# A change to a kernel

A Trainium2 kernel in raw Bass. Each change is traced through the code before it is run; then its result is given, and at the end why.

## The inputs

From the reference program:

~~~python
D_MODEL = 1024
BATCH = 1
SEQ = 1024
DEPTH = 1
HEAD_DIM = 64
RWKV_HEADS = 8
RWKV_WIDTH = RWKV_HEADS * HEAD_DIM
DECAY_LORA = 32
AAA_LORA = 32
ATTN_HEADS = 8
ATTN_WIDTH = ATTN_HEADS * HEAD_DIM
MIX_WIDTH = RWKV_WIDTH + ATTN_WIDTH
Q_RANK = 256
KV_RANK = 128
IDX_HEADS = 4
IDX_DIM = 64
TOPK_MAX = 256
Q_BLOCK = 128
NORM_EPS = 1e-6
LN_EPS = 1e-5
GN_EPS = 64e-5
SHIFT_SIZES = [RWKV_WIDTH, RWKV_WIDTH, RWKV_WIDTH, DECAY_LORA, AAA_LORA]
SHIFT_COLS = sum(SHIFT_SIZES)
IN_SIZES = [SHIFT_COLS, RWKV_WIDTH, Q_RANK, KV_RANK, IDX_DIM, IDX_HEADS, ATTN_WIDTH]
IN_COLS = sum(IN_SIZES)
SHIFT_SPLITS = np.cumsum(SHIFT_SIZES)[:-1].tolist()
IN_SPLITS = np.cumsum(IN_SIZES)[:-1].tolist()
DEPTH_2 = 2
MLA_HEADS = 4
QK_NOPE = 128
QK_ROPE = 64
V_HEAD = 128
Q_RANK_2 = 384
KV_RANK_2 = 256
ROPE_THETA = 10000.0
HG_HEADS = 4
HG_KEY = 128
HG_VAL = 128
HG_CHUNK = 64
MLA_WIDTH = MLA_HEADS * V_HEAD
HG_WIDTH = HG_HEADS * HG_VAL
HG_FDIM = HG_HEADS * HG_KEY
DENSE_FF = 2816
def setup_inputs(seed=0):
    out = dict(first_inputs(seed))
    for name, value in second_inputs(seed + 1).items():
        if name != "x":
            out[name + "_2"] = value
    return out
def setup_inputs(seed=0):
    import zlib
    import numpy as np
    out = dict(_drawn_inputs(seed))
    spreads = {}
    factors = {'k_k': 3.022,
     'kv_norm_g': 3.813,
     'kidx_g': 3.337,
     'kidx_b': 4.185,
     'q_a_norm_2': 4.445,
     'kv_a_norm_2': 3.872,
     'hg_lower_bounds_2': 6.107,
     'hg_out_norm_2': 4.143,
     'ffn_norm_2': 2.842}
    for name, (base, spread) in spreads.items():
        noise = np.random.default_rng([zlib.crc32(name.encode()), seed]).standard_normal(out[name].shape)
        drawn = base * np.exp(spread * noise) if base else spread * noise
        out[name] = __import__('jax').numpy.asarray(drawn.astype(out[name].dtype))
    for name, factor in factors.items():
        out[name] = (out[name] * factor).astype(out[name].dtype)
    return out
~~~

## The kernel

This version passes the check below. Parts that the changes do not touch are left out, as marked.

~~~python
import math
from contextlib import ExitStack
import numpy as np
import concourse.bass as bass
from concourse import mybir
F32 = mybir.dt.float32
F32R = mybir.dt.float32r
I32 = mybir.dt.int32
U32 = mybir.dt.uint32
ALU = mybir.AluOpType
ACT = mybir.ActivationFunctionType
AX = mybir.AxisListType.X
T = 1024
D = 1024
P = 128
NT = T // P
KD = D // P
HALF = 512
NEG = -1.0e30
TAKEN = -3.0e38
CH = 64
NCH = T // CH
# ... lines 23 to 25 left out
SLOTS = 256
NEXP = 8
# ... lines 28 to 30 left out
NPASS = (2 * T - NEXP) // ROOM + NEXP
# ... lines 32 to 51 left out
    def __init__(self, eng, sem, base=0):
        self.eng, self.sem, self.base, self.n = eng, sem, base, 0
# ... lines 54 to 57 left out
class Core:
# ... lines 59 to 64 left out
    def settle(self, eng):
        eng.sem_inc(self.passed, 1)
# ... lines 67 to 70 left out
        o, _ = VEC[name]
# ... lines 72 to 78 left out
    def sem(self, name):
        s = self.nc.alloc_semaphore(f"{self.name}_{name}")
        self.sems.append(s)
        return s
# ... lines 83 to 93 left out
def pairs(eng, count, body, first=0):
    lo, hi = first // 2, count // 2
    if hi - lo > 1:
        with eng.Fori(lo, hi, 1) as i:
            for u in range(2):
                body(2 * i + u, u, i)
    else:
        for i in range(lo, hi):
            for u in range(2):
                body(2 * i + u, u, i)
    if count % 2 and count > first:
        body(count - 1, 0, count // 2)
def load_constants(core):
    nc, d = core.nc, core.dram
    st = Stage(core, "const")
# ... lines 109 to 111 left out
        def _(sp):
            sp.dma_start(core.cst[:, :], d["constants"]).then_inc(loaded, 16)
            sp.dma_start(core.vec[:, :], d["vectors"]).then_inc(loaded, 16)
            sp.wait_ge(loaded, 32)
    st.end()
def norm_transpose(core, name, x, xT, gain, source, out=None, room=None, router=None, moves=()):
    nc = core.nc
    st = Stage(core, name)
# ... lines 120 to 128 left out
    gain_in, summed, mean, root, inverse = (st.sem(x) for x in ("gain_in", "summed", "mean", "root", "inverse"))
    scaled, turned, rounded, placed = (st.sem(x) for x in ("scaled", "turned", "rounded", "placed"))
# ... lines 131 to 228 left out
def gemm_t(core, name, weights, count, kb, xT, dest, first=0, func=ACT.Copy):
    nc = core.nc
    st = Stage(core, name)
# ... lines 232 to 234 left out
    with nc.Block(name) as block:
        @block.sync
        def _(sp):
            def load(n, u):
                src = weights[first + n] if isinstance(n, int) else \
                    weights[bass.ds(n + first, 1)].rearrange("a p n -> p (a n)")
                sp.dma_start(w[:, u, :], src).then_inc(loaded[u], 16)
            for n in range(min(2, count)):
                load(n, n)
            def ahead(n, u, i):
                sp.wait_ge(product, n - 1)
                load(n, u)
            pairs(sp, count, ahead, first=2)
        @block.tensor
        def _(pe):
            def one(n, u, i):
                pe.wait_ge(loaded[u], (i + 1) * 16)
                pe.wait_ge(psum_free, n + 1)
                for k in range(kb):
                    for h in range(2):
                        last = nc.tensor.matmul(core.ps[:, 2 * u + h, :], w[:, u, k * P:(k + 1) * P],
                                                xT[:, k, h * HALF:(h + 1) * HALF], start=(k == 0), stop=(k == kb - 1))
                last.then_inc(product, 1)
            pairs(pe, count, one)
        @block.scalar
        def _(act):
            act.sem_inc(psum_free, 2)
            def one(n, u, i):
                act.wait_ge(product, n + 1)
                nc.scalar.activation(dest(n), core.ps[:, 2 * u:2 * u + 2, :].rearrange("p a n -> p (a n)"),
                                     func).then_inc(psum_free, 1)
            pairs(act, count, one)
    st.end()
def projections(core, name, weights, xT, segments):
    nc = core.nc
    st = Stage(core, name)
    raw = st.sb("raw", [P, 2, KD * P])
# ... lines 272 to 291 left out
    with nc.Block(name) as block:
        @block.sync
        def _(sp):
            def load(n, u):
                src = weights[n] if isinstance(n, int) else weights[bass.ds(n, 1)].rearrange("a p n -> p (a n)")
                sp.dma_start(raw[:, u, :], src).then_inc(loaded[u], 16)
            for n in range(min(2, total)):
                load(n, n)
            def ahead(n, u, i):
                sp.wait_ge(split, n - 1)
                load(n, u)
            pairs(sp, total, ahead, first=2)
# ... lines 304 to 345 left out
        def _(dve):
            def split_block(n, u):
                dve.wait_ge(rounded, n + 1)
                nc.vector.tensor_tensor(low[:, u, :], raw[:, u, :], high[:, u, :].bitcast(F32), ALU.subtract).then_inc(split, 1)
            pairs(dve, total, lambda n, u, i: split_block(n, u))
    st.end()
def rwkv_operands(core, big, small, decay_end, bonus, rate, cum):
    nc, d = core.nc, core.dram
    st = Stage(core, "operands")
# ... lines 355 to 367 left out
     bounded, inverse, spreaded, turned, unit, products, heads, removed, decayed, grown) = (
        st.sem(x) for x in ("loaded", "zeroed", "ones", "scaled", "step", "own_scaled", "own_step", "keyed", "squared", "lowrank", "lora",
                            "gates", "scanned", "eased", "keys", "lengths", "rooted", "bounded", "inverse", "spread", "turned", "unit",
                            "products", "heads", "removed", "decayed", "grown"))
    with nc.Block("operands") as block:
        @block.sync
        def _(sp):
            sp.dma_start(up[:, 0, :], d["w_up"]).then_inc(loaded, 16)
            sp.dma_start(up[:, 1, :], d["a_up"]).then_inc(loaded, 16)
            sp.wait_ge(loaded, 32)
        @block.gpsimd
        def _(pool):
            nc.gpsimd.memset(bonus[:, :, 0:1], 0.0).then_inc(zeroed, 1)
            for j in range(4):
                pool.wait_ge(eased, j + 1)
                pool.wait_ge(unit, j + 1)
                nc.gpsimd.tensor_tensor(A[:, j, :], A[:, j, :], KK[:, j, :], ALU.mult).then_inc(removed, 1)
# ... lines 385 to 439 left out
        def _(pe):
            pe.wait_ge(loaded, 32)
            pe.wait_ge(lowr, 2)
            for j in range(4):
                if j >= 2:
                    pe.wait_ge(gates, 2 * (j - 1))
                for h in range(2):
                    for m in range(2):
                        rows = slice(32 * m, 32 * m + 32)
# ... lines 449 to 539 left out
def rwkv_chunks(core, big, decay_end, moves):
    nc = core.nc
    st = Stage(core, "chunks")
# ... lines 543 to 558 left out
    q_ready, q_copied, upd_ready, updated = ([st.sem(f"{x}{g}") for g in range(2)] for x in ("q_ready", "q_copied", "upd_ready", "updated"))
# ... lines 560 to 579 left out
    with nc.Block("chunks") as block:
        @block.sync
        def _(sp):
            for to, source in moves:
                sp.dma_start(to, source).then_inc(fetched_beside, 16)
            sp.wait_ge(fetched_beside, 16 * len(moves))
# ... lines 586 to 611 left out
        def _(pe):
# ... lines 613 to 616 left out
            def body(p, n, m, u):
# ... lines 618 to 651 left out
                def products(b):
# ... lines 653 to 841 left out
    st = Stage(core, "rwkv_out")
# ... lines 843 to 852 left out
        st.sem(x) for x in ("loaded", "sums", "centred", "squared", "counted", "meanvar", "rooted", "inverse", "spread", "turned",
                            "scaled", "added", "up", "up_done", "latent_made", "latent_done", "absorbed", "absorb_done"))
    with nc.Block("rwkv_out") as block:
        @block.sync
        def _(sp):
            sp.dma_start(down[:, :, :], d["spill_down"][:, 0:2, :]).then_inc(loaded, 16)
            for n in range(4):
                sp.dma_start(w_uq[:, n, :], d["w_uq"][n]).then_inc(loaded, 16)
            sp.dma_start(latent_T, d["spill_down"][:, 2, :]).then_inc(loaded, 16)
            sp.dma_start(w_uk[:, :, :], d["w_uk"]).then_inc(loaded, 16)
            sp.dma_start(w_uv[:, :, :], d["w_uv"]).then_inc(loaded, 16)
            sp.wait_ge(loaded, 16 * 8)
# ... lines 865 to 978 left out
    st = Stage(core, name)
# ... lines 980 to 983 left out
    mean_ready, centred_done, squared, sums, meansq, rooted, inverse, spreaded, turned, d_link = (
        st.sem(x) for x in ("mean_ready", "centred", "squared", "sums", "meansq", "rooted", "inverse", "spread", "turned", "d_link"))
# ... lines 986 to 1016 left out
        def _(act):
            for i, g in enumerate(groups):
                if g[4]:
                    act.wait_ge(centred_done, 1)
                for b in g[0]:
                    nc.scalar.activation(sq[:, b, :], x[:, b, :], ACT.Square).then_inc(squared, 1)
            for i, g in enumerate(groups):
                act.wait_ge(meansq, i + 1)
                nc.scalar.activation(stat[:, 1, i, :], stat[:, 0, i, :], ACT.Sqrt).then_inc(rooted, 1)
                act.wait_ge(inverse, i + 1)
                nc.scalar.activation(spread[i], stat[:, 2, i, :].unsqueeze(2).to_broadcast([P, NT, P]), ACT.Copy).then_inc(spreaded, 1)
# ... lines 1028 to 1061 left out
    st = Stage(core, name)
    turned, free = st.sem("turned"), st.sem("free")
# ... lines 1064 to 1066 left out
        def _(pe):
            for n, g in enumerate(groups):
                if n >= 2:
                    pe.wait_ge(free, n - 1)
                for m, (_, src) in enumerate(g):
                    last = nc.tensor.transpose(core.ps[:, n % 2, m * P:(m + 1) * P], src, core.c("eye"))
                last.then_inc(turned, 1)
        @block.scalar
        def _(act):
            for n, g in enumerate(groups):
                act.wait_ge(turned, n + 1)
                for m, (dst, _) in enumerate(g):
                    last = nc.scalar.activation(dst, core.ps[:, n % 2, m * P:m * P + dst.shape[1]], ACT.Copy)
                last.then_inc(free, 1)
# ... lines 1081 to 1085 left out
def projections_and_keys(core, name, weights, first, xT, segments, idxT, keysT, weight, masks, relu, seen, order, buf):
    nc = core.nc
    st = Stage(core, name)
    raw = st.sb("raw", [P, 2, KD * P])
# ... lines 1090 to 1118 left out
    with nc.Block(name) as block:
        @block.sync
        def _(sp):
            for n in range(N):
                if n >= 2:
                    sp.wait_ge(split, n - 1)
                sp.dma_start(raw[:, n % 2, :], weights[first + n]).then_inc(loaded[n % 2], 16)
# ... lines 1126 to 1194 left out
        def _(pool):
            for n in range(N):
                u = n % 2
                pool.wait_ge(rounded, n + 1)
                if n >= 2:
                    pool.wait_ge(product, n - 1)
                if n >= 1 and spread(n) > spread(n - 1) + 1:
                    pool.wait_ge(compared, WIDE * (spread(n - 1) + 2))
                nc.gpsimd.tensor_tensor(low[:, u, :], raw[:, u, :], high[:, u, :].bitcast(F32), ALU.subtract).then_inc(split, 1)
        @block.vector
        def _(dve):
# ... lines 1206 to 1230 left out
            value = level[:, :].bitcast(F32)
# ... lines 1232 to 1274 left out
def attention(core, name, heads, scores, values, masks, scale, outT, fill=False, moves=()):
    nc = core.nc
    st = Stage(core, name)
    masked_s = st.sb("masked", [P, 2, T])
# ... lines 1279 to 1286 left out
    with nc.Block(name) as block:
# ... lines 1288 to 1290 left out
            def _(sp):
                for to, source in moves:
                    sp.dma_start(to, source).then_inc(moved, 16)
                sp.wait_ge(moved, 16 * len(moves))
        if fill:
            blank = st.sb("blank", [P, D])
            blanked, filled = st.sem("blanked"), st.sem("filled")
            @block.gpsimd
            def _(pool):
                nc.gpsimd.memset(blank[:, :], 0.0).then_inc(blanked, 1)
            @block.sync
            def _(sp):
                sp.wait_ge(blanked, 1)
                for j in range(NPASS):
                    sp.dma_start(core.dram["y_slot"][j * ROOM:(j + 1) * ROOM, :].rearrange("(b p) n -> p b n", b=3),
                                 blank[0:ROOM // 3, :].unsqueeze(1).to_broadcast([ROOM // 3, 3, D])).then_inc(filled, 16)
                sp.wait_ge(filled, 16 * NPASS)
# ... lines 1308 to 1384 left out
def pair_products(core, name, dst, units, gate=None, scale=1.0, rows=P):
    nc = core.nc
    st = Stage(core, name)
# ... lines 1388 to 1390 left out
        def _(pe):
            for n, parts in enumerate(units):
                if n >= 4:
                    pe.wait_ge(free, n - 3)
                for h in range(2):
                    for m, (w, x) in enumerate(parts):
                        last = nc.tensor.matmul(core.ps[0:rows, 2 * (n % 4) + h, :], w, x[:, h * HALF:(h + 1) * HALF],
                                                start=(m == 0), stop=(m == len(parts) - 1))
                last.then_inc(product, 1)
# ... lines 1400 to 1403 left out
            def _(act):
                for n in range(len(units)):
                    act.wait_ge(product, n + 1)
                    nc.scalar.activation(dst(n), ps(n), ACT.Copy, scale=scale).then_inc(free, 1)
        else:
            @block.vector
            def _(dve):
                for n in range(len(units)):
                    dve.wait_ge(product, n + 1)
                    nc.vector.tensor_tensor(dst(n), ps(n), gate(n), ALU.mult).then_inc(free, 1)
# ... lines 1414 to 1416 left out
    st = Stage(core, name)
# ... lines 1418 to 1420 left out
        def _(sp):
            for dst, src in moves:
                sp.dma_start(dst, src).then_inc(loaded, 16)
            sp.wait_ge(loaded, 16 * len(moves))
    st.end()
def product_and_norm(core, name, xT, weights, source, gain_row, normed, out=None, router=False):
    nc = core.nc
    st = Stage(core, name)
# ... lines 1429 to 1431 left out
    raw = st.sb("raw", [P, 2, HALF])
# ... lines 1433 to 1439 left out
    rows = None if out is None else st.sb("rows", [P, 2, D])
# ... lines 1441 to 1444 left out
    router_in, turned, copied, scored = (st.sem(n) for n in ("router_in", "turned", "copied", "scored"))
# ... lines 1446 to 1448 left out
    (xin, gain_in, rounded, split, used, product, added, summed, eased, mean, root, inverse, scaled, written) = (
        st.sem(n) for n in ("xin", "gain_in", "rounded", "split", "used", "product", "added", "summed", "eased", "mean", "root",
                            "inverse", "scaled", "written"))
# ... lines 1452 to 1594 left out
def lift_and_norm(core, name, w_q, w_k, w_v, down, queries, keys, values, key_rope, table, oT, gain, gated, sq):
    nc = core.nc
    st = Stage(core, name)
    units = [(w_k[n], (3, 4)) for n in range(4)] + [(w_q[n], (0, 1, 2)) for n in range(8)]
    U = len(units)
    raw = st.sb("raw", [P, 2, 3 * P])
# ... lines 1601 to 1616 left out
     v_made, v_placed, squared, sums, gated_done, meansq, rooted, inverse, spreaded, turned, normed) = (
        st.sem(x) for x in ("loaded_v", "rounded", "split", "x_rounded", "x_split", "product", "freed_a", "freed_d", "key_scaled",
                            "key_made", "key_placed", "v_rounded", "v_split", "v_made", "v_placed", "squared", "sums", "gated",
                            "meansq", "rooted", "inverse", "spread", "turned", "normed"))
    with nc.Block(name) as block:
        @block.sync
        def _(sp):
            for n in range(U):
                if n >= 2:
                    sp.wait_ge(split, n - 1)
                sp.dma_start(raw[:, n % 2, 0:size(n)], units[n][0]).then_inc(loaded[n % 2], 16)
                if n == 3:
                    sp.dma_start(raw_v[:, :, :], w_v.rearrange("(k p) n -> p k n", p=P)).then_inc(loaded_v, 16)
        @block.tensor
        def _(pe):
# ... lines 1632 to 1670 left out
            for b in range(NT):
# ... lines 1672 to 1675 left out
                rows = slice(b * P, (b + 1) * P)
# ... lines 1677 to 1684 left out
        def _(act):
            copy = nc.scalar.activation
            def round_unit(n):
# ... lines 1688 to 1690 left out
                copy(high[:, n % 2, 0:size(n)], raw[:, n % 2, 0:size(n)], ACT.Copy).then_inc(rounded, 1)
# ... lines 1692 to 1725 left out
        def _(dve):
            tt = nc.vector.tensor_tensor
            def split_unit(n):
                dve.wait_ge(rounded, n + 1)
                part = (slice(None), n % 2, slice(0, size(n)))
                tt(low[part], raw[part], high[part].bitcast(F32), ALU.subtract).then_inc(split, 1)
# ... lines 1732 to 1763 left out
def projections_and_norms(core, name, weights, xT, segments, down, room, z, gains, table=None):
    nc = core.nc
    st = Stage(core, name)
    raw = room[:, 0:2, :]
# ... lines 1768 to 1779 left out
    squared, pooled, sums, meansq, rooted, inverse, spreaded, turned = (
        st.sem(x) for x in ("squared", "pooled", "sums", "meansq", "rooted", "inverse", "spread", "turned"))
# ... lines 1782 to 1792 left out
    with nc.Block(name) as block:
        @block.sync
        def _(sp):
            def load(n, u):
                src = weights[n] if isinstance(n, int) else weights[bass.ds(n, 1)].rearrange("a p n -> p (a n)")
                sp.dma_start(raw[:, u, :], src).then_inc(loaded[u], 16)
            for u in range(2):
                sp.sem_inc(loaded[u], 16)
            if table is not None:
                sp.dma_start(room[:, 2, :].bitcast(I32), core.dram["positions"].to_broadcast([P, T])).then_inc(angles, 16)
            def ahead(n, u, i):
                sp.wait_ge(split, n - 1)
                load(n, u)
            pairs(sp, total, ahead, first=2)
        @block.tensor
        def _(pe):
            def one(n, u, seg, m, i):
                pe.wait_ge(split, n + 1)
                pe.wait_ge(psum_free, n + 1)
                core.settle(pe)
# ... lines 1813 to 1819 left out
            def behind(s):
# ... lines 1821 to 1833 left out
            blocks(pe, one, behind)
        @block.scalar
        def _(act):
            act.sem_inc(psum_free, 2)
            def round_block(n_loads, u):
                act.wait_ge(loaded[u], n_loads)
                nc.scalar.activation(high[:, u, :], raw[:, u, :], ACT.Copy).then_inc(rounded, 1)
            round_block(16, 0)
            def one(n, u, seg, m, i):
                if not isinstance(n, int) or n + 1 < total:
                    if not isinstance(n, int) or n >= 1:
# ... lines 1845 to 1849 left out
            def behind(s):
# ... lines 1851 to 1867 left out
            blocks(act, one, behind)
        @block.vector
        def _(dve):
            def split_block(n, u):
                dve.wait_ge(rounded, n + 1)
                nc.vector.tensor_tensor(low[:, u, :], raw[:, u, :], high[:, u, :].bitcast(F32), ALU.subtract).then_inc(split, 1)
# ... lines 1874 to 1890 left out
            first = segments[0][0] + 2
            summed = segments[0][0] + segments[1][0] + 2
# ... lines 1893 to 1896 left out
            pairs(dve, first, lambda n, u, i: split_block(n, u), first=2)
# ... lines 1898 to 1905 left out
            pairs(dve, summed, lambda n, u, i: split_block(n, u), first=first)
# ... lines 1907 to 1910 left out
            for n in range(summed, summed + 3):
# ... lines 1912 to 1915 left out
            for n in range(summed + 3, total):
# ... lines 1917 to 1923 left out
def inputs_and_gates(core, name, l, xT, weights, inputs, qk, z, small):
    nc = core.nc
    st = Stage(core, name)
    raw = st.sb("raw", [P, 2, HALF])
# ... lines 1928 to 1934 left out
        st.sem(x) for x in ("shifted", "exps", "sigmoids", "ready", "logs", "decayed", "d_link"))
    tiny = 2.0 ** -60
    with nc.Block(name) as block:
        @block.sync
        def _(sp):
            for k in range(KD):
                if k >= 2:
                    sp.wait_ge(split, k - 1)
                sp.dma_start(raw[:, k % 2, :], weights[k * P:(k + 1) * P, :]).then_inc(loaded[k % 2], 16)
        @block.tensor
        def _(pe):
            for k in range(KD):
                pe.wait_ge(split, k + 1)
                for b in range(NT):
                    c = slice(b * P, (b + 1) * P)
# ... lines 1950 to 1958 left out
        def _(act):
            def round_step(k):
# ... lines 1961 to 1963 left out
                nc.scalar.activation(high[:, k % 2, :], raw[:, k % 2, :], ACT.Copy).then_inc(rounded, 1)
# ... lines 1965 to 1981 left out
        def _(dve):
            link = Links(dve, d_link)
            tt, ts = nc.vector.tensor_tensor, nc.vector.tensor_scalar
            def split_step(k):
                dve.wait_ge(rounded, k + 1)
                tt(rest[:, k % 2, :], raw[:, k % 2, :], high[:, k % 2, :].bitcast(F32), ALU.subtract).then_inc(split, 1)
# ... lines 1988 to 2008 left out
                last = ts(z[:, j, :], z[:, j, :], low[:, 7, j:j + 1], low[:, 6, j:j + 1], ALU.mult, ALU.add)
            link(last)
            split_step(4)
            link(ts(wide(z), wide(z), 1e-30, None, ALU.max))
            split_step(5)
            ts(wide(small), wide(z), tiny, 1 / tiny, ALU.min, ALU.mult).then_inc(ready, 1)
            dve.wait_ge(ready, 1)
            ts(wide(z), wide(z), tiny, None, ALU.max).then_inc(ready, 1)
            split_step(6)
            split_step(7)
            dve.wait_ge(logs, 2)
            tt(wide(z), wide(z), wide(small), ALU.add).then_inc(decayed, 1)
            dve.wait_ge(decayed, 1)
            for b in range(NT):
                dve.wait_ge(product, b + 1)
                nc.vector.tensor_copy(inputs[:, b, :], core.ps[:, b, :])
    st.end()
def decay_rows(core, name, z, log_decays):
    nc = core.nc
    st = Stage(core, name)
    turned = st.sem("turned")
    with nc.Block(name) as block:
        @block.tensor
        def _(pe):
            for b in range(NT):
                for j in range(4):
                    last = nc.tensor.transpose(core.ps[:, b, j * P:(j + 1) * P], z[:, j, b * P:(b + 1) * P], core.c("eye"))
                last.then_inc(turned, 1)
        @block.scalar
        def _(act):
            for b in range(0, NT, 2):
                act.wait_ge(turned, b + 1)
                nc.scalar.activation(log_decays[:, b, :], core.ps[:, b, :], ACT.Copy)
        @block.vector
        def _(dve):
            for b in range(1, NT, 2):
                dve.wait_ge(turned, b + 1)
                nc.vector.tensor_copy(log_decays[:, b, :], core.ps[:, b, :])
    st.end()
def gated_chunks(core, name, qk, log_decays, inputs, oT):
    nc = core.nc
    st = Stage(core, name)
    H = 4
    decays = st.sb("decays", [P, 2, 2 * P])
    value = st.sb("value", [P, 2, HALF])
    span = st.sb("span", [P, 2, H, 8, CH])
    qs = st.sb("qs", [P, 2, H, 8, CH])
    ks = st.sb("ks", [P, 2, H, 8, CH])
    prod = st.sb("prod", [P, 2, 7, CH])
    attn = st.sb("attn", [P, 2, CH])
    kt = st.sb("kt", [P, 2, P])
# ... lines 2060 to 2066 stand in the diff
    half = lambda h: slice(64 * (h // 2), 64 * (h // 2) + 64)
    o_psum = ps[:, 6, 256:512].rearrange("p (h n) -> p h n", h=H)
    def skewed(eng, ahead, behind):
        def step(n, u, i):
            ahead(n, u, i)
            behind(n - 1, 1 - u, i - (1 - u))
        ahead(0, 0, 0)
        step(1, 1, 0)
# ... lines 2075 to 2097 stand in the diff
                    pool.wait_ge(s["blank"], 4)
                if not isinstance(n, int) or n >= 1:
                    pool.wait_ge(s["o_ready"], n)
                if not isinstance(n, int) or n >= 2:
                    pool.wait_ge(s["state_new"], n * H)
                core.settle(pool)
                nc.gpsimd.tensor_copy(ends[:, u, :], span[:, u, :, 6, CH - 1]).then_inc(s["ends"], 1)
                if not isinstance(n, int) or n >= 2:
                    pool.wait_ge(s["products"], n - 1)
                    core.settle(pool)
                for l in range(LEVELS):
                    last = nc.gpsimd.tensor_tensor(split(ks[:, u, :, l, :], l, 0), split(span[:, u, :, l, :], l, 0),
                                                   split(qk[:, 1, :, bass.ds(n * CH, CH)], l, 0), ALU.mult)
# ... lines 2111 to 2132 stand in the diff
                for h in (0, 2, 1, 3):
                    p0 = 64 * (h // 2)
                    last = mm(ps[:, h, :], decays[p0:p0 + 64, u, (h % 2) * P:(h % 2 + 1) * P], core.c("spans", p0, p0 + 64),
                              start=True, stop=True)
                last.then_inc(s["summed"], 1)
            def behind(n, u, i, sums=True):
                pe.wait_ge(s["q_ready"], n + 1)
                pe.wait_ge(s["k_ready"], n + 1)
                pe.wait_ge(s["raw"], 2 * (n + 1))
                core.settle(pe)
                for l in range(7):
                    for h in (0, 2, 1, 3):
                        last = mm(ps[half(h), 4 + h % 2, l * CH:(l + 1) * CH], ks[:, u, h, l, :], qs[:, u, h, l if l < 6 else 7, :],
                                  start=True, stop=True)
                last.then_inc(s["products"], 1)
                pe.wait_ge(s["k_end"], n + 1)
                if not isinstance(n, int) or n >= 1:
                    pe.wait_ge(s["o_stored"], n)
                core.settle(pe)
                for h in (0, 2, 1, 3):
                    last = mm(ps[half(h), 6, (h % 2) * P:(h % 2 + 1) * P], ks[:, u, h, 7, :], core.c("eye"), start=True, stop=True)
                last.then_inc(s["turned"], 1)
# ... lines 2155 to 2161 stand in the diff
                    mm(ps[:, 7, h * P:(h + 1) * P], kt[:, h % 2, :], value[:, u, h * P:(h + 1) * P], start=True, stop=True)
                pe.wait_ge(s["attn_ready"], n + 1)
                pe.wait_ge(s["q_state"], n + 1)
                core.settle(pe)
                for h in range(H):
                    mm(o_psum[:, h, :], state[:, h, :], qs[:, u, h, 6, :], start=True, stop=False)
                    last = mm(o_psum[:, h, :], value[:, u, h * P:(h + 1) * P], attn[:, h % 2, :], start=False, stop=True)
                last.then_inc(s["o_ready"], 1)
            ahead(0, 0, 0)
            ahead(1, 1, 0)
            pairs(pe, NCH - 2, behind)
            behind(NCH - 2, 0, NCH // 2 - 1, sums=False)
            behind(NCH - 1, 1, NCH // 2 - 1, sums=False)
        @block.scalar
        def _(act):
            def ahead(n, u, i):
                cols = bass.ds(n * CH, CH)
                if not isinstance(n, int) or n >= 2:
                    act.wait_ge(s["products"], n - 1)
                nc.scalar.activation(ks[:, u, :, 6, :], qk[:, 1, :, cols], ACT.Copy).then_inc(s["raw"], 1)
                nc.scalar.activation(qs[:, u, :, 7, :], qk[:, 0, :, cols], ACT.Copy).then_inc(s["raw"], 1)
                if not isinstance(n, int) or n >= 2:
                    act.wait_ge(s["q_state"], n - 1)
                    act.wait_ge(s["k_end"], n - 1)
                    act.wait_ge(s["ends"], n - 1)
                    act.wait_ge(s["k_ready"], n - 1)
                act.wait_ge(s["summed"], n + 1)
                nc.scalar.activation(span[:, u, :, :, :].rearrange("p h l n -> p (h l n)"),
                                     ps[:, 0:4, :].rearrange("p a n -> p (a n)"), ACT.Exp).then_inc(s["span_exp"], 1)
            def behind(n, u, i, spans=True):
                act.wait_ge(s["turned"], n + 1)
                act.wait_ge(s["o_ready"], n + 1)
                nc.scalar.activation(kt[:, :, :], ps[:, 6, 0:256].rearrange("p (h n) -> p h n", h=2), ACT.Copy).then_inc(s["k_rows"], 1)
                if spans:
                    ahead(n + 2, u, i + 1)
                act.wait_ge(s["o_ready"], n + 2)
                nc.scalar.activation(oT[:, :, bass.ds(n * CH, CH)], o_psum, ACT.Copy).then_inc(s["o_stored"], 1)
            ahead(0, 0, 0)
            ahead(1, 1, 0)
            pairs(act, NCH - 2, behind)
            behind(NCH - 2, 0, NCH // 2 - 1, spans=False)
            behind(NCH - 1, 1, NCH // 2 - 1, spans=False)
        @block.vector
        def _(dve):
            def scores(n, u, i):
                dve.wait_ge(s["products"], n + 1)
                if not isinstance(n, int) or n >= 1:
                    dve.wait_ge(s["attn_ready"], n)
                nc.vector.tensor_tensor(prod[:, :, :, :], ps[:, 4:6, :].rearrange("p h (l n) -> p h l n", l=8)[:, :, 0:7],
                                        core.c("decaylevel").rearrange("p (l n) -> p l n", l=7).unsqueeze(1)
                                        .to_broadcast([P, 2, 7, CH]), ALU.mult).then_inc(s["masked"], 1)
                dve.wait_ge(s["masked"], n + 1)
                dve.wait_ge(s["o_ready"], n + 1)
                nc.vector.tensor_reduce(attn[:, :, :], prod[:, :, :, :].rearrange("p h l n -> p h n l"), AX, ALU.add)\
                    .then_inc(s["attn_ready"], 1)
            def factors(n, u, i):
                cols = bass.ds(n * CH, CH)
                dve.wait_ge(s["span_exp"], n + 1)
                if not isinstance(n, int) or n >= 2:
                    dve.wait_ge(s["o_ready"], n)
# ... lines 2222 to 2224 left out
                last.then_inc(s["q_ready"], 1)
                nc.vector.tensor_tensor(qs[:, u, :, 6, :], span[:, u, :, 6, :], qk[:, 0, :, cols], ALU.mult).then_inc(s["q_state"], 1)
            def advance(n, u, i):
                dve.wait_ge(s["o_ready"], n + 2)
                dve.wait_ge(s["ends"], n + 1)
                for h in range(H):
                    nc.vector.scalar_tensor_tensor(state[:, h, :], state[:, h, :], ends[:, u, h:h + 1],
                                                   ps[:, 7, h * P:(h + 1) * P], ALU.mult, ALU.add).then_inc(s["state_new"], 1)
# ... lines 2233 to 2236 left out
            for u in range(2):
                nc.vector.memset(qs[:, u, :, 0:6, :], 0.0).then_inc(s["blank"], 1)
                nc.vector.memset(ks[:, u, :, 0:6, :], 0.0).then_inc(s["blank"], 1)
            dve.wait_ge(s["blank"], 4)
            factors(0, 0, 0)
            step(1, 1, 0)
            pairs(dve, NCH, step, first=2)
            scores(NCH - 1, 1, NCH // 2 - 1)
            advance(NCH - 1, 1, NCH // 2 - 1)
    st.end()
def route(core, gates, slots, experts, tiles, index):
    nc, d = core.nc, core.dram
    st = Stage(core, "route")
    logits = st.sb("logits", [P, NT, NEXP])
    top = st.sb("top", [P, NT, 8])
    which = st.sb("which", [P, NT, 8], U32)
# ... lines 2253 to 2265 left out
    first = st.sb("first", [P, NPASS + 1])
    slotf = st.sb("slotf", [P, 2, NT])
    zero = st.sb("zero", [P, (NPASS + 1) * ROOM // P], U32)
    d_link, e_done, counted, cleared, listed, ranked, diffed, numbered, matched, summed, copied, spread = (
        st.sem(x) for x in ("d_link", "exp", "counted", "cleared", "listed", "ranked", "diffed", "numbered", "matched", "summed",
                            "copied", "spread"))
    pairs_of = [(k, b) for k in range(2) for b in range(NT)]
    with nc.Block("route") as block:
        @block.tensor
        def _(pe):
# ... lines 2276 to 2283 left out
            for n, (k, b) in enumerate(pairs_of):
                pe.wait_ge(matched, n + 1)
                mm(core.ps[0:1, 2, 0:ROOM], core.c("tok")[:, b:b + 1], equal[:, n % 4, :],
                   start=(n == 0), stop=(n == len(pairs_of) - 1)).then_inc(summed, 1)
# ... lines 2288 to 2293 left out
        def _(act):
            act.wait_ge(diffed, 1)
            nc.scalar.activation(g[:, 1, :], g[:, 0, :], ACT.Exp).then_inc(e_done, 1)
        @block.vector
        def _(dve):
# ... lines 2299 to 2332 left out
            for n, (k, b) in enumerate(pairs_of):
                if n >= 4:
                    dve.wait_ge(summed, n - 3)
# ... lines 2336 to 2342 left out
            link(ts(first[:, :], core.c("pass"), float(ROOM), None, ALU.mult))
            link(tt(left[:, :, :], by_expert(ex[:, 4, :]), by_pass(first[:, :]), ALU.is_le))
            link(tt(over[:, :, :], left[:, :, :], over[:, :, :], ALU.subtract))
            link(tt(ex[:, 5, :], ex[:, 4, :], ex[:, 0, :], ALU.add))
            link(tt(left[:, :, :], by_expert(ex[:, 5, :]), by_pass(first[:, :]), ALU.subtract))
            link(tt(left[:, :, :], left[:, :, :], over[:, :, :], ALU.mult))
            link(nc.vector.tensor_reduce(ef[:, :], left[:, :, :], AX, ALU.add))
            link(ts(first[:, :], ef[:, :], float(MAIN), None, ALU.is_gt))
            link(ts(ef[:, :], ef[:, :], 0.0, None, ALU.is_gt))
            link(tt(ef[:, :], ef[:, :], first[:, :], ALU.add))
            link(nc.vector.tensor_copy(tiles[:, :], ef[:, :]))
            dve.wait_ge(summed, len(pairs_of))
# ... lines 2355 to 2359 left out
        def _(pool):
            nc.gpsimd.iota(count[:, :], pattern=[[1, ROOM]], base=0, channel_multiplier=0).then_inc(numbered, 1)
            nc.gpsimd.memset(zero[:, :], 0).then_inc(cleared, 1)
            pool.wait_ge(cleared, 1)
            nc.gpsimd.dma_start(d["slot_token"].rearrange("(p n) one -> p (n one)", p=P), zero[:, :]).then_inc(listed, 16)
            pool.wait_ge(listed, 16)
    st.end()
def swiglu_passes(core, name, NC, weights, out, experts=None, tiles=None, residual=None):
    nc, d = core.nc, core.dram
    st = Stage(core, name)
    NB, AHEAD = 4, 2
# ... lines 2371 to 2373 left out
    raw = st.sb("raw", [P, NB, 3, D])
# ... lines 2375 to 2388 left out
    (summed, y_loaded, indexed, gathered, turned, x_high, x_low, rounded, split, product, silu_done, hid_made, hid_rounded, hid_split, down,
     y_copied_a, y_copied_v, written) = (
        st.sem(x) for x in ("summed", "y_loaded", "indexed", "gathered", "turned", "x_high", "x_low", "rounded", "split", "product", "silu", "hid_made",
# ... lines 2392 to 2405 left out
    def passes(eng, body, otherwise=None):
# ... lines 2407 to 2411 left out
        with eng.Fori(0, n_pass, 1) as j:
            n = eng.value_load(tiles[0:1, bass.ds(j, 1)], min_val=0, max_val=2)
# ... lines 2414 to 2420 left out
    with nc.Block(name) as block:
        @block.sync
        def _(sp):
            def fetch(e, f, v):
                row = f if e is None else e * NC + f
                src = weights[row] if isinstance(row, int) else weights[bass.ds(row, 1)].rearrange("a p n -> p (a n)")
                sp.dma_start(raw[:, v, :, :].rearrange("p a n -> p (a n)"), src).then_inc(loaded[v], 16)
# ... lines 2428 to 2441 left out
            else:
                first = sp.value_load(experts[0:1, 0:1], min_val=0, max_val=NEXP - 1)
# ... lines 2444 to 2452 left out
        def _(pool):
            def gather(j):
# ... lines 2455 to 2460 left out
                for a in range(2):
                    nc.gpsimd.indirect_dma_start(xs[:, a, :], None, d["h_rows"],
                                                 bass.IndirectOffsetOnAxis(ap=index[:, a:a + 1], axis=0)).then_inc(gathered, 16)
                pool.wait_ge(gathered, 32 * (j + 1))
            def fetch_rows(j):
                rows = slice((j % n_pass) * SLOTS, (j % n_pass + 1) * SLOTS)
                pool.dma_start(xs[:, :, :], d["h_rows"][rows, :].rearrange("(a p) n -> p a n", p=P)).then_inc(gathered, 32)
# ... lines 2468 to 2541 left out
        def _(act):
            act.sem_inc(y_copied_a, 2)
            def round_chunk(n, v, parts=(0, 1, 2)):
                if 0 in parts:
                    act.wait_ge(loaded[v], n)
                for t in parts:
                    nc.scalar.activation(high[:, v, t, :], raw[:, v, t, :], ACT.Copy).then_inc(rounded, 1)
# ... lines 2549 to 2551 left out
            def write(j):
                act.dma_start(out[bass.ds(j * SLOTS, SLOTS), :].rearrange("(a p) n -> p a n", p=P), y[:, :, :]).then_inc(written, 16)
# ... lines 2554 to 2557 left out
            def one_pass(j, width, shift):
                def one(f, u):
# ... lines 2560 to 2566 left out
                    else:
                        act.wait_ge(summed, 2 * (j * NC + f) + 1)
# ... lines 2569 to 2590 left out
        def _(dve):
# ... lines 2592 to 2603 left out
            def split_chunk(v, n, parts=(0, 1, 2)):
                for t in parts:
                    dve.wait_ge(rounded, 3 * n + t + 1)
                    nc.vector.tensor_tensor(low[:, v, t, :], raw[:, v, t, :], high[:, v, t, :].bitcast(F32), ALU.subtract).then_inc(split, 1)
# ... lines 2608 to 2611 left out
            def one_pass(j, width, shift):
                def one(f, u):
                    h = slice(0, width)
                    up = bank(u, 1, SLOTS)
                    ahead = (u + AHEAD) % NB, j * NC + f + AHEAD
# ... lines 2617 to 2654 left out
def expert_passes(core, name, NC, weights, out, experts, tiles, slots, index):
    nc, d = core.nc, core.dram
    st = Stage(core, name)
    NB, NR, AHEAD, UNITS = 4, 2, 2, 6
    KEPT = MAIN + P
    assert NC % NB == 0
    raw = st.sb("raw", [P, NR, 3, D])
# ... lines 2662 to 2676 left out
        st.sem(x) for x in ("indexed", "gathered", "turned", "x_high", "x_low", "rounded", "split", "gate", "up", "silu", "hid_made",
                            "hid_rounded", "hid_split", "down", "y_main", "y_rest", "tail_moved", "written", "padded", "tokens", "scattered"))
# ... lines 2679 to 2702 left out
    with nc.Block(name) as block:
        @block.sync
        def _(sp):
# ... lines 2706 to 2709 left out
            first = sp.value_load(experts[0:1, 0:1], min_val=0, max_val=NEXP - 1)
# ... lines 2711 to 2723 left out
        def _(pool):
# ... lines 2725 to 2730 left out
            def list_and_gather(j):
                for a in range(3):
                    first, count = tile_cols(a)
# ... lines 2734 to 2754 left out
        def _(pe):
# ... lines 2756 to 2767 left out
            def one_pass(j, width):
                pe.wait_ge(x_low, UNITS * (j + 1))
                core.settle(pe)
                def down_tile(v, a, first, last_one):
                    for h in range(2):
                        c = slice(h * HALF, (h + 1) * HALF)
                        if a < 2:
                            rows = slice(a * P, (a + 1) * P)
# ... lines 2776 to 2837 left out
        def _(act):
# ... lines 2839 to 2843 left out
            def place(a, h, n):
                first, count = tile_cols(a)
# ... lines 2846 to 2889 left out
        def _(dve):
# ... lines 2891 to 2896 left out
            def place(a, h, n):
                first, count = tile_cols(a)
# ... lines 2899 to 2942 left out
def combine_and_norm(core, x, source, gates, slots, gain_row, out):
    nc, d = core.nc, core.dram
    st = Stage(core, "combine")
    rows = st.sb("rows", [P, 2 * NT, D])
# ... lines 2947 to 2952 left out
        st.sem(n) for n in ("gain_in", "added", "squared", "mean", "root", "inverse", "normed", "written"))
    with nc.Block("combine") as block:
        @block.sync
        def _(sp):
            for b in range(NT):
                sp.dma_start(x[:, b, :], source[b * P:(b + 1) * P, :]).then_inc(loaded[b], 16)
            sp.dma_start(gain[:, :], gain_row.to_broadcast([P, D])).then_inc(gain_in, 16)
            for b in range(NT):
                sp.wait_ge(normed, b + 1)
                sp.dma_start(out[b * P:(b + 1) * P, :], x[:, b, :]).then_inc(written, 16)
            sp.wait_ge(written, 16 * NT)
        @block.gpsimd
        def _(pool):
            for n in range(2 * NT):
                b, k = divmod(n, 2)
                nc.gpsimd.indirect_dma_start(rows[:, n, :], None, d["y_slot"],
                                             bass.IndirectOffsetOnAxis(ap=slots[:, k, b:b + 1], axis=0)).then_inc(gathered[n], 16)
        @block.scalar
        def _(act):
            for b in range(NT):
                act.wait_ge(added, 2 * b + 2)
                if b >= 2:
                    act.wait_ge(squared, b - 1)
                nc.scalar.activation(junk[:, b % 2, :], x[:, b, :], ACT.Square, accum_out=stat[:, 0, b:b + 1]).then_inc(squared, 1)
                act.wait_ge(mean, b + 1)
                nc.scalar.activation(stat[:, 2, b:b + 1], stat[:, 1, b:b + 1], ACT.Sqrt).then_inc(root, 1)
# ... lines 2979 to 3010 left out
        core = Core(nc, dram, ctx)
# ... lines 3012 to 3025 left out
def expert_ffn(core, source, out):
    nc, d = core.nc, core.dram
    with nc.sbuf_tensor("gates", [P, 2, NT], F32) as gates, nc.sbuf_tensor("slots", [P, 2, NT], U32) as slots, \
            nc.sbuf_tensor("experts_of", [P, NPASS + 1], U32) as experts, nc.sbuf_tensor("tiles", [P, NPASS + 1], U32) as tiles:
# ... lines 3030 to 3036 left out
def mix_layer(core, l, table, source, out, dump):
    nc, d = core.nc, core.dram
    with ExitStack() as s1:
# ... lines 3040 to 3043 left out
        with ExitStack() as s2:
            sb2 = lambda name, shape: s2.enter_context(nc.sbuf_tensor(f"{name}{l}", shape, F32))
            qk = sb2("qk", [P, 2, 4, T])
            inputs = as_rows(mixT[:, 0:4, :])
# ... lines 3048 to 3057 left out
            log_decays = sb2("log_decays", [P, NT, HALF])
            decay_rows(core, f"decay_rows{l}", z, log_decays)
            gated_chunks(core, f"gated{l}", qk, log_decays, inputs, z)
        with ExitStack() as s2:
            sb2 = lambda name, shape: s2.enter_context(nc.sbuf_tensor(f"{name}{l}", shape, F32))
# ... lines 3063 to 3125 left out
    st = Stage(core, "index_w")
    turned = st.sem("turned")
    with nc.Block("index_w") as block:
        @block.tensor
        def _(pe):
            for b in range(NT):
                last = nc.tensor.transpose(core.ps[:, b // 4, (b % 4) * P:(b % 4 + 1) * P], small[:, b * P:(b + 1) * P], core.c("eye"))
            last.then_inc(turned, 1)
        @block.scalar
        def _(act):
            act.wait_ge(turned, 1)
            for b in range(NT):
                o = (b % 4) * P + 64
                nc.scalar.activation(weight[:, b, :], core.ps[:, b // 4, o:o + IDX_HEADS], ACT.Copy, scale=IDX_HEADS ** -0.5)
# ... lines 3140 to 3148 left out
def constants():
# ... lines 3150 to 3152 left out
    def put(name, value):
        o, w = CST[name]
        value = np.asarray(value, np.float32)
# ... lines 3156 to 3178 left out
def laid_out(a):
# ... lines 3180 to 3190 left out
    def put(name, value):
        o, wd = VEC[name]
        value = np.asarray(value).reshape(-1)
        value = np.concatenate([value, np.zeros(wd * P - value.size, value.dtype)])
# ... lines 3195 to 3260 left out
~~~

## The check

Each version is built for the chip and then run in the instruction-level simulator with its race detector on. The run must end, and the outputs must be finite and agree with the reference within bounds. A version can fail by a data race, a semaphore race, a deadlock, NaN or inf, wrong values, a read of memory that it has not written, or a refusal by the build. The simulator fills memory that was never written with NaN and refuses most reads of bytes that still belong to an earlier tile. The race detector takes semaphore waits and drains, with what follows from them, as order. Queue order serves between TensorE's matmuls and transposes, except in the row-tile case below; on another engine it does not order a compute instruction's write after an earlier compute instruction's read, whatever the distance. It also counts as data races, when nothing orders them, two engines on one PSUM bank and 32-partition quadrant, reads included; two matmuls from different row tiles of one tiling mode into one bank and quadrant; and two Pool instructions in which different Q7 cores both read or both write the same 16 partitions, the cores being counted from each operand's start partition. A wait on an engine's compute instruction covers its earlier compute instructions. Most reads of SBUF or PSUM bytes last written under another tensor's name are refused, padding included.

## Change 1, to the kernel above

~~~diff
--- before.py
+++ after.py
@@ -2060,7 +2060,7 @@
     state = st.sb("state", [P, H, P])
     ends = st.sb("ends", [P, 2, H])
     names = ("decays_in", "value_in", "state_new", "summed", "span_exp", "q_ready", "k_ready", "raw", "k_end", "products", "masked",
-             "attn_ready", "q_state", "ends", "blank", "turned", "k_rows", "o_ready", "o_stored")
+             "attn_ready", "q_state", "ends", "blank", "turned", "k_rows", "o_ready", "o_stored", "value_blank")
     s = {x: st.sem(x) for x in names}
     ps = core.ps
     split = lambda x, l, side: x.rearrange("p h (b two n) -> p h b two n", two=2, n=1 << l)[:, :, :, side]
@@ -2075,23 +2075,35 @@
         pairs(eng, NCH, step, first=2)
         behind(NCH - 1, 1, NCH // 2 - 1)
     with nc.Block(name) as block:
+        @block.sync
+        def _(sp):
+            def ahead(n, u, i):
+                if not isinstance(n, int) or n >= 2:
+                    sp.wait_ge(s["summed"], n - 1)
+                    core.settle(sp)
+                rows = slice(64 * u, 64 * u + 64)
+                for m in range(2):
+                    c = slice(256 * m, 256 * m + 256)
+                    half_rows = slice(64 * m, 64 * m + 64)
+                    sp.dma_start(decays[half_rows, u, :], log_decays[rows, bass.ds(i, 1), c].rearrange("p b n -> p (b n)"))\
+                        .then_inc(s["decays_in"], 16)
+            def behind(n, u, i):
+                if isinstance(n, int) and n == 0:
+                    sp.wait_ge(s["value_blank"], 1)
+                else:
+                    sp.wait_ge(s["o_ready"], n)
+                    core.settle(sp)
+                rows = slice(64 * u, 64 * u + 64)
+                for m in range(2):
+                    c = slice(256 * m, 256 * m + 256)
+                    sp.dma_start(value[64 * m:64 * m + 64, u, c], inputs[rows, bass.ds(i, 1), c].rearrange("p b n -> p (b n)"))\
+                        .then_inc(s["value_in"], 16)
+            skewed(sp, ahead, behind)
         @block.gpsimd
         def _(pool):
             nc.gpsimd.memset(state[:, :, :], 0.0).then_inc(s["state_new"], H)
             pool.wait_ge(s["state_new"], H)
-            nc.gpsimd.memset(value[:, :, :], 0.0).then_inc(s["value_in"], 1)
-            pool.wait_ge(s["value_in"], 1)
-            def ahead(n, u, i):
-                if not isinstance(n, int) or n >= 2:
-                    pool.wait_ge(s["summed"], n - 1)
-                    core.settle(pool)
-                rows = slice(64 * u, 64 * u + 64)
-                for m in range(2):
-                    c = slice(256 * m, 256 * m + 256)
-                    nc.gpsimd.tensor_copy(decays[64 * m:64 * m + 64, u, :], log_decays[rows, bass.ds(i, 1), c].rearrange("p b n -> p (b n)"))\
-                        .then_inc(s["decays_in"], 1)
-                    pool.wait_ge(s["decays_in"], 2 * n + m + 1)
-                    core.settle(pool)
+            nc.gpsimd.memset(value[:, :, :], 0.0).then_inc(s["value_blank"], 1)
             def behind(n, u, i):
                 pool.wait_ge(s["span_exp"], n + 1)
                 if isinstance(n, int) and n < 2:
@@ -2111,22 +2123,15 @@
                 last.then_inc(s["k_ready"], 1)
                 nc.gpsimd.tensor_tensor(ks[:, u, :, 7, :], span[:, u, :, 7, :], qk[:, 1, :, bass.ds(n * CH, CH)], ALU.mult)\
                     .then_inc(s["k_end"], 1)
-                pool.wait_ge(s["k_end"], n + 1)
-                core.settle(pool)
-                rows = slice(64 * u, 64 * u + 64)
-                for m in range(2):
-                    c = slice(256 * m, 256 * m + 256)
-                    nc.gpsimd.tensor_copy(value[64 * m:64 * m + 64, u, c], inputs[rows, bass.ds(i, 1), c].rearrange("p b n -> p (b n)"))\
-                        .then_inc(s["value_in"], 1)
-                    pool.wait_ge(s["value_in"], 2 * n + m + 2)
-                    core.settle(pool)
-            skewed(pool, ahead, behind)
+            behind(0, 0, 0)
+            behind(1, 1, 0)
+            pairs(pool, NCH, behind, first=2)
         @block.tensor
         def _(pe):
             mm = nc.tensor.matmul
             pe.sem_inc(s["o_ready"], 1)
             def ahead(n, u, i):
-                pe.wait_ge(s["decays_in"], 2 * n + 2)
+                pe.wait_ge(s["decays_in"], 32 * n + 32)
                 if not isinstance(n, int) or n >= 1:
                     pe.wait_ge(s["span_exp"], n)
                 core.settle(pe)
@@ -2155,7 +2160,7 @@
                 if sums:
                     ahead(n + 2, u, i + 1)
                 pe.wait_ge(s["k_rows"], n + 1)
-                pe.wait_ge(s["value_in"], 2 * (n + 1) + 1)
+                pe.wait_ge(s["value_in"], 32 * (n + 1))
                 pe.wait_ge(s["state_new"], (n + 1) * H)
                 core.settle(pe)
                 for h in range(H):
~~~

### Trace

1. The hunks, in order.
 - The names tuple gains the semaphore `value_blank`.
 - A new `sync` block issues two DMAs per step into `decays` (slot `u`, `decays_in` +16 each) and two into `value` (slot `u`, `value_in` +16 each), under `skewed(sp, ahead, behind)`.
 - The Pool `ahead` is removed, and the `value` memset now counts `value_blank`.
 - The Pool copies into `value` go, with the waits on `k_end` and `value_in`. `skewed` becomes `behind(0)`, `behind(1)` and `pairs` from 2.
 - The PE wait on `decays_in` goes from `2 * n + 2` to `32 * n + 32`.
 - The PE wait on `value_in` goes from `2 * (n + 1) + 1` to `32 * (n + 1)`.

2. Shapes and legality of the new DMAs. `decays[half_rows, u, :]` is 64 partitions by 256. Its source, `log_decays[rows, bass.ds(i, 1), c]`, is 64 by 1 by 256, flattened to 64 by 256. For n=5, u=1 and i=2, rows 64..127 of block 2 are tokens 320..383, which is chunk 5. `value` uses the same index arithmetic, and `behind(n - 1, 1 - u, i - (1 - u))` keeps i = n // 2. Both ends are SBUF, which DMA reaches, and partitions come from dim 0. `log_decays` is F32 by its `sb2`. The lines that make `mixT`, of which `inputs` is a part, and the default dtype of `st.sb` are left out; nothing printed makes these DMAs casts.

3. Who writes `value` before it is read? The Pool memset covers both slots and counts `value_blank` 1. SP waits `s["value_blank"], 1` in `behind(0)`, ahead of every value DMA in its program, so both slots are blank before any DMA writes. PE reads only after `value_in`, whose increments come from DMAs issued after that wait. The zero quarters are therefore ordered.

4. Slot reuse in `decays`. SP `ahead(2)` waits `summed` >= 1, which is PE `ahead(0)` finished reading slot 0. `ahead(3)` waits 2 for slot 1, and `ahead(15)` waits 14, PE `ahead(13)`. Each overwrite follows its reader.

5. Slot reuse in `value`. `o_ready` starts at 1 by `pe.sem_inc`, and PE `behind(n)` makes it n + 2. SP `behind(2)` waits 2, so PE `behind(0)` is done. `behind(15)` waits 15, so PE `behind(13)` is done. `behind(1)` waits 1, which the initial increment meets; it writes the unused slot 1. The overwrites are ordered.

6. Could the new SP queue order deadlock? SP runs a0, a1, b0, a2, b1, a3, b2, a4. a2 needs PE `ahead(0)`, fed by a0. a3 needs PE `ahead(1)`, fed by a1. b2 needs PE `behind(0)`, which contains `ahead(2)` (fed by a2) and needs b0. a4 needs `summed` 3, also inside PE `behind(0)`. b3 needs PE `behind(1)`, fed by a3 and b1. Every need points to an earlier SP entry, so no cycle appears here.

7. The waits removed from Pool. The `k_end` wait stood before the copies to `value`. Does `ks[:, u, :, 7, :]` at n + 2 still follow its earlier write and read? Pool at step m waits `o_ready` >= m. For m=2 that is PE `behind(0)`, which waited `k_end` >= 1 and read slot 7 for `turned`. Both accesses are ordered before the overwrite. `ends` is likewise covered by the printed wait `state_new, n * H`: at m=2 it is 8, `advance(0)` done, which waited for `ends` 1. The removed waits on `summed` and `decays_in` were there for copies that Pool no longer makes.

8. The counts on `decays_in`, first trips. SP issues a0 (two DMAs, total 32) and a1 (two more, total 64). `ahead` waits only for n >= 2, so no line lies between a0 and a1: four DMAs can be in flight on one semaphore. PE `ahead(0)` waits `decays_in` >= 32. Must those 32 come from a0? The Trainium skill on DMA states that each participating engine posts its own +1 as its data lands, and that completion is not FIFO per issuing engine. Two DMAs sharing one semaphore can meet a wait before the earlier one has fully landed. Reaching 32 of 64 can therefore mix increments from a0 and a1, and does not establish that slot 0 is filled.

9. Does a later wait close it? In a middle trip, a2 waits `summed` >= 1 and a3 waits `summed` >= 2. The latter says PE `ahead(1)` passed its wait at 64, and says nothing of a2. So a2 and a3 can be in flight together while PE `ahead(2)` waits for 96 out of a possible 128. The ambiguity lasts through the loop. The neighbouring loaders that run ahead, such as `gemm_t`, count on `loaded[u]`, one semaphore per slot; here `decays_in` is one semaphore for both slots.

10. `value_in` has the same form. b0 issues two DMAs, then a2 waits only for `summed` 1, then b1 passes on `o_ready` >= 1 and issues two more. PE `behind(0)` waits `value_in` >= 32 with up to 64 possible. b2 waits for PE `behind(0)`, so b1 and b2 can overlap too, at the wait for 64 of 96.

11. Weighing. Layout, blanking, slot reuse and queue order hold. The fault met first is the PE wait `32 * n + 32` at n=0: the increments of a0 and a1 are unordered with each other and either set can help meet it. That is a wait that different increments can meet. The possible stale read of `decays` follows from it, as a data race behind the ambiguous wait. The race detector is expected to report the semaphore, on `decays_in`, with `value_in` next in line.

Verdict before the run: it fails with a semaphore race (chance of passing: 9 in 100).

### Result

The version failed with a semaphore race.

~~~text
SemaphoreRace: PE (I-10119) waits for semaphore $101 gated0_decays_in >= 32, which can be met by SP (I-9942) (incremented it to 16), SP (I-9943) (incremented it to 32) and also by SP (I-9944) (incremented it to 48), SP (I-9945) (incremented it to 64): on hardware the wait may pass after either.
~~~

## Trying a fix

Steps 8 to 10 found it: I-9942 and I-9943 are a0's DMAs, I-9944 and I-9945 a1's, and PE I-10119 is `ahead(0)` waiting for 32 on `gated0_decays_in`. Each slot needs its own count, for `value_in` too.

~~~diff
--- before.py
+++ after.py
@@ -2060,5 +2060,5 @@
     state = st.sb("state", [P, H, P])
     ends = st.sb("ends", [P, 2, H])
-    names = ("decays_in", "value_in", "state_new", "summed", "span_exp", "q_ready", "k_ready", "raw", "k_end", "products", "masked",
+    names = ("decays_in0", "decays_in1", "value_in0", "value_in1", "state_new", "summed", "span_exp", "q_ready", "k_ready", "raw", "k_end", "products", "masked",
              "attn_ready", "q_state", "ends", "blank", "turned", "k_rows", "o_ready", "o_stored", "value_blank")
     s = {x: st.sem(x) for x in names}
@@ -2087,5 +2087,5 @@
                     half_rows = slice(64 * m, 64 * m + 64)
                     sp.dma_start(decays[half_rows, u, :], log_decays[rows, bass.ds(i, 1), c].rearrange("p b n -> p (b n)"))\
-                        .then_inc(s["decays_in"], 16)
+                        .then_inc(s[f"decays_in{u}"], 16)
             def behind(n, u, i):
                 if isinstance(n, int) and n == 0:
@@ -2098,5 +2098,5 @@
                     c = slice(256 * m, 256 * m + 256)
                     sp.dma_start(value[64 * m:64 * m + 64, u, c], inputs[rows, bass.ds(i, 1), c].rearrange("p b n -> p (b n)"))\
-                        .then_inc(s["value_in"], 16)
+                        .then_inc(s[f"value_in{u}"], 16)
             skewed(sp, ahead, behind)
         @block.gpsimd
@@ -2132,5 +2132,5 @@
             pe.sem_inc(s["o_ready"], 1)
             def ahead(n, u, i):
-                pe.wait_ge(s["decays_in"], 32 * n + 32)
+                pe.wait_ge(s[f"decays_in{u}"], (i + 1) * 32)
                 if not isinstance(n, int) or n >= 1:
                     pe.wait_ge(s["span_exp"], n)
@@ -2161,5 +2161,5 @@
                     ahead(n + 2, u, i + 1)
                 pe.wait_ge(s["k_rows"], n + 1)
-                pe.wait_ge(s["value_in"], 32 * (n + 1))
+                pe.wait_ge(s[f"value_in{u}"], (i + 1) * 32)
                 pe.wait_ge(s["state_new"], (n + 1) * H)
                 core.settle(pe)
~~~

On each slot, the next pair of DMAs follows `summed` or `o_ready` from a PE step that already passed its wait, so 32 * (i + 1) has one possible set of increments. PE `ahead(n + 2, u, i + 1)` counts 64 at n = 0, matching a0 and a2; the last step reaches 256. Two more semaphores are taken. A fault hidden behind the first message, likely in left-out lines, is the remaining risk, and a modest one. Chance of passing: 87 in 100.

The patched version passed the check.

The run confirms, in the simulator and not on a chip, that a count per slot ends the reported race, and no further fault was reported; the forecast's remaining risk did not show. The patch cures the fault: SP still loads both slots ahead, and no wait is added, so no overlap is given up. The `value_in` lines passed along with those for `decays_in`; no run tested them alone.

## Why change 1 failed

The rule is in the message, and the Trainium skill's DMA page gives the mechanism, as step 8 says: a count that two unordered sets of increments can fill does not say which set has landed. Before the change the Pool code raised `decays_in` by 1 per copy and waited `2 * n + m + 1` after each, so the increments came in order. A chip would be exposed too: the skill reports stale reads on trn2 from this pattern, so PE could multiply a partly filled `decays`.

The trace in hindsight. The verdict before the run was right, by the reported cause, and step 8 decided it. Step 10 names the same fault in `value_in`; the failing run stopped at `decays_in`, so that one was never reported, and the patched version mends both at once. The patched version keeps the SP order, the slot waits and the `value_blank` order of steps 3 to 7, and its pass supports their closing in the simulator. Step 2 left the code that makes `mixT`, of which `inputs` is a part, and the default dtype of `st.sb` open as left out.

To carry over. When copies by an engine that waits after each one become DMAs issued ahead, check that every increment a wait does not count is ordered after the wait or after the increments that it counts. Where neither holds, as with DMAs for two slots in flight on one semaphore, the first slot's count does not show that this slot has landed.
